# A change to a kernel

A Trainium2 kernel in raw Bass. Each change is traced through the code before it is run; then its result is given, and at the end why.

## The inputs

From the reference program:

~~~python
D_MODEL = 1024
BATCH = 1
SEQ = 256
DEPTH = 1
DEC_BATCH = 8
DEC_SEQ = 1
PAST_LEN = 2048
PAGE_SIZE = 128
SSD_HEADS = 16
SSD_HEADDIM = 64
SSD_D = SSD_HEADS * SSD_HEADDIM
SSD_GROUPS = 2
D_STATE = 128
CONV_W = 4
CONV_DIM = SSD_D + 2 * SSD_GROUPS * D_STATE
SSD_CHUNK = 64
HG_HEADS = 8
HG_DK = 128
HG_DV = 128
HG_D = HG_HEADS * HG_DV
HG_CHUNK = 32
D_MIX = SSD_D + HG_D
IN_SPLITS = (SSD_D, CONV_DIM, SSD_HEADS, HG_HEADS * HG_DK, HG_HEADS * HG_DK, HG_D, HG_D)
IN_COLS = sum(IN_SPLITS)
N_EGROUPS = 4
EXPERTS_PER_GROUP = 4
N_EXPERTS = N_EGROUPS * EXPERTS_PER_GROUP
EXPERT_FF = 512
TOP_K = 2
PLE_DIM = 256
EPS = 1e-6
kernel_name = 'hybrid_ssd_hgrn2_hmoe_decode_step'
~~~

The reference program's inputs, by name, type and shape:

~~~text
x_prompt: float32 [1, 256, 1024]
x_sample: float32 [8, 1, 1024]
state_ssm: float32 [1, 8, 16, 64, 128]
state_conv: float32 [1, 8, 3, 1536]
state_hgrn: float32 [1, 8, 8, 128, 128]
p_prompt: float32 [1, 1, 256, 256]
p_sample: float32 [1, 8, 1, 256]
norm_mix_w: float32 [1, 1024]
w_in: float32 [1, 1024, 6672]
conv_w: float32 [1, 4, 1536]
conv_b: float32 [1, 1536]
dt_bias: float32 [1, 16]
a_log: float32 [1, 16]
d_skip: float32 [1, 16]
ssd_norm_w: float32 [1, 1024]
lb_logits: float32 [2, 1024]
hg_norm_w: float32 [1, 1024]
w_out: float32 [1, 2048, 1024]
norm_ffn_w: float32 [1, 1024]
w_router_group: float32 [1, 1024, 4]
b_router_group: float32 [1, 4]
w_router_expert: float32 [1, 1024, 16]
b_router_expert: float32 [1, 4, 4]
w_exp_gate: float32 [1, 16, 1024, 512]
w_exp_up: float32 [1, 16, 1024, 512]
w_exp_down: float32 [1, 16, 512, 1024]
norm_ple_w: float32 [1, 1024]
w_ple_gate: float32 [1, 1024, 1024]
w_ple_proj: float32 [1, 256, 1024]
final_norm_w: float32 [1024]
~~~

## The kernel

This version passes the check below. Parts that the changes do not touch are left out, as marked.

~~~python
from contextlib import ExitStack
import concourse.bass as bass
import numpy as np
from concourse import mybir
ALU = mybir.AluOpType
ACT = mybir.ActivationFunctionType
AX = mybir.AxisListType
F32 = mybir.dt.float32
BF16 = mybir.dt.bfloat16
P = 128
D = 1024
NP_, NS = 256, 8
T = NP_ + NS
KT = D // P
# ... lines 15 to 52 left out
K_EPS = K_TOK + 3
# ... lines 54 to 82 left out
    def add(self, *name):
        self.at[name] = len(self.at)
# ... lines 85 to 108 left out
def make_jobs():
    a, v = JobList(), JobList()
    for ft in range(KT):
        a.add("xT", ft)
# ... lines 113 to 128 left out
    for tt in range(2):
        for half in range(2):
            v.add("xs", tt, half)
    for n in range(P_F - 4, P_V + 8):
        a.add("proj", n)
    for f in range(KT):
        v.add("y", f)
    for q in range(H // 4):
        for part in range(3):
            a.add("diff", q, part)
        if q == 2:
            for half in range(2):
                a.add("vs", half)
    for i in range(2):
        a.add("st", i)
    for tt in range(2):
        for half in range(2):
            a.add("vtok", tt, half)
    for h in range(HH):
        v.add("lv", h)
        v.add("off", h)
        if h:
            v.add("os", h - 1)
        if h == Y_NORM_AT:
            for g in range(G):
                a.add("yn", g)
        a.add("proj", P_Z + 2 * h)
        if h:
            for name in ("klt", "o", "sth"):
                a.add(name, h - 1)
        a.add("proj", P_Z + 2 * h + 1)
    for name in ("klt", "o", "sth"):
        a.add(name, HH - 1)
    v.add("os", HH - 1)
    v.add("ot")
    for h in range(HH):
        a.add("on", h)
    for c in range(KT):
        v.add("mix", c)
    a.add("norm", 1)
    v.add("rlog")
    v.add("rt")
    for tt in range(3):
        for half in range(2):
            a.add("ht", tt, half)
    v.add("cnt")
    v.add("idx")
    for i in range(2):
        v.add("tab", i)
    a.add("norm", 2)
    for c in range(KT):
        v.add("pg", c)
    a.add("norm", 3)
    v.add("sd")
    for tt in range(3):
        for half in range(2):
            (v if tt == 1 or (tt == 2 and half) else a).add("out", tt, half)
    return a, v
def build(nc, ins, outs, consts):
    ja, jv = make_jobs()
    ds = bass.ds
    def dram(name, shape):
        return nc.dram_tensor(name, shape, F32, kind="Internal").ap()
    bc_rows = dram("bc_rows", (NS, 2 * G * N))
    v_rows = dram("v_rows", (NS, HH * DV))
    h_rows = dram("h_rows", (T, D))
    pair_rows = dram("pair_rows", (TOP_K * T, D))
    h_halves = h_rows.rearrange("t (h c) -> (t h) c", h=2)
    pair_halves = pair_rows.rearrange("t (h c) -> (t h) c", h=2)
    w_in = ins["w_in"][0].rearrange("(k p) c -> p k c", p=P)
    w_out = ins["w_out"][0].rearrange("(k p) c -> p k c", p=P)
    w_pg = ins["w_ple_gate"][0].rearrange("(k p) c -> p k c", p=P)
    w_pp = ins["w_ple_proj"][0].rearrange("(k p) c -> p k c", p=P)
    ctx = ExitStack()
    with ctx:
        def sb(name, shape):
            return ctx.enter_context(nc.sbuf_tensor(name, shape, F32))
        def sem(name):
            return ctx.enter_context(nc.semaphore(name))
        K = sb("K", [P, K_N])
        ident = K[:, K_ID:K_ID + P]
        ones = K[:, K_ONES:K_ONES + P]
        eps = K[:, K_EPS:K_EPS + 1]
        xT = sb("xT", [P, KT, T])
        hT = sb("hT", [P, KT, T])
        sq = sb("sq", [P, KT, T])
        prm = sb("prm", [P, R_N + 8])
        rstd = sb("rstd", [P, 2, T])
        arena = sb("arena", [P, ARENA])
        used = [0]
        def carve(*shape, at=None):
            if at is not None:
                used[0] = at
            n = int(np.prod(shape))
            v = arena[:, used[0]:used[0] + n]
            used[0] += n
            assert used[0] <= ARENA, used[0]
            if len(shape) == 1:
                return v
            names = "abcd"[:len(shape)]
            return v.rearrange(f"p ({' '.join(names)}) -> p {' '.join(names)}",
                               **{c: s for c, s in zip(names, shape)})
        PR = carve(NPROJ, T)
        W = carve(2, 4096)
        smalls = carve(900)
        early = used[0]
# ... lines 235 to 335 left out
        sq_end = carve(KT, T)
# ... lines 337 to 377 left out
        chips = sb("chips", [P, 2])
# ... lines 379 to 384 left out
        bank = [ctx.enter_context(nc.psum_tensor(f"bank{i}", [P, 512], F32)) for i in range(8)]
        a_full, a_took = sem("a_full"), sem("a_took")
        v_full, v_took = sem("v_full"), sem("v_took")
# ... lines 388 to 395 left out
        sq_done, norm_done = sem("sq_done"), sem("norm_done")
        sq_sum, counting_ready, rv_ready = sem("sq_sum"), sem("counting_ready"), sem("rv_ready")
# ... lines 398 to 437 left out
        ld_pg, ld_pp, x_new = sem("ld_pg"), sem("ld_pp"), sem("x_new")
# ... lines 439 to 444 left out
        def _(eng):
# ... lines 446 to 451 left out
            for g, c in enumerate(starts):
# ... lines 453 to 455 left out
                if g >= 2:
                    eng.wait_ge(a_full, ja["proj", 4 * g - 5] + 1)
                eng.dma_start(W[:, g % 2].rearrange("p (k c) -> p k c", k=KT), w_in[:, :, c:c + 512]
                              ).then_inc(w_slot[g % 2], 16)
            def w_out_group(g):
                if g < 2:
                    eng.wait_ge(a_full, ja["proj", 4 * (11 + g) + 3] + 1)
                else:
                    eng.wait_ge(v_full, jv["mix", 2 * (g - 2) + 1] + 1)
# ... lines 465 to 501 left out
            eng.wait_ge(v_full, jv["os", HH - 1] + 1)
# ... lines 503 to 506 left out
            eng.wait_ge(v_full, jv["ot"] + 1)
# ... lines 508 to 514 left out
            eng.wait_ge(v_full, jv["mix", 5] + 1)
            load_up(2)
            load_down(3)
            eng.wait_ge(v_full, jv["mix", KT - 1] + 1)
# ... lines 519 to 580 left out
            for tt, (t0, n) in enumerate(TOK):
                if tt != 1:
                    eng.wait_ge(a_took, ja["out", tt, 1 if tt == 0 else 0] + 1)
                if tt:
                    eng.wait_ge(v_took, jv["out", tt, 1] + 1)
# ... lines 586 to 589 left out
        def _(eng):
# ... lines 591 to 597 left out
            eng.dma_start(rb[:, 0:4], ins["b_router_group"][0:1].to_broadcast([P, 4])).then_inc(ld_r, 16)
            eng.dma_start(rb[:, 4:20], ins["b_router_expert"][0:1].rearrange("o g e -> o (g e)").to_broadcast([P, E])
                          ).then_inc(ld_r, 16)
            eng.dma_start(outs[6][0, :, 0:2], ins["state_conv"][0, :, 1:3]).then_inc(store, 16)
            n_store = 1
            def s1_load(b):
                eng.dma_start(S1[:, b % 4], ins["state_ssm"][0, b].rearrange("h p n -> (h p) n")
                              .rearrange("(f q) n -> q f n", q=P)).then_inc(s1_in[b % 4], 16)
            def s1_store(b):
                eng.wait_ge(s1_new, KT * (b + 1))
                eng.dma_start(outs[5][0, b].rearrange("h p n -> (h p) n").rearrange("(f q) n -> q f n", q=P),
                              S1[:, b % 4]).then_inc(s1_out[b % 4], 16)
            def bc_load(b):
                eng.dma_start(BCb[b % 4], bc_rows[b:b + 1].to_broadcast([P, 2 * G * N])).then_inc(bcb_in[b % 4], 16)
            eng.wait_ge(w_slot[0], 16)
            for b in range(4):
                s1_load(b)
            eng.wait_ge(v_took, jv["bcs"] + 1)
            eng.dma_start(bc_rows, bcs[:, :]).then_inc(bcs_out, 16)
            eng.wait_ge(bcs_out, 16)
            for b in range(4):
                bc_load(b)
            eng.wait_ge(a_took, ja["tail", 2] + 1)
            eng.dma_start(outs[3][0, 0], tail[0:3]).then_inc(tail_out, 16)
            eng.dma_start(outs[6][0, :, 2], tail[3:11]).then_inc(tail_out, 16)
            for b in range(NS):
                if b + 4 < NS:
                    eng.wait_ge(s1_new, KT * (b + 1))
                    bc_load(b + 4)
                s1_store(b)
                if 1 <= b < NS - 3:
                    eng.wait_ge(s1_out[b - 1], 16)
                    s1_load(b + 3)
            def s2_load(b):
                eng.dma_start(S2[:, b % 2], ins["state_hgrn"][0, b].rearrange("h k v -> k h v")).then_inc(s2_in[b % 2], 16)
            def s2_store(b):
                eng.wait_ge(s2_new, HH * (b + 1))
                eng.dma_start(outs[7][0, b].rearrange("h k v -> k h v"), S2[:, b % 2]).then_inc(s2_out[b % 2], 16)
            def vb_load(b):
                eng.dma_start(vb[b % 2], v_rows[b:b + 1].to_broadcast([P, HH * DV])).then_inc(vb_in[b % 2], 16)
            fill = consts[:, K_N:K_N + ZEROS].rearrange("p (o t) -> p o t", o=1).to_broadcast([P, 8, ZEROS])
            eng.dma_start(pair_rows.rearrange("r d -> (r d)").rearrange("(p o t) -> p o t", p=P, o=8), fill
                          ).then_inc(zeroed, 16)
            for p in range(4):
                eng.wait_ge(s1_out[p], 16 * 2)
            for b in range(2):
                s2_load(b)
            eng.wait_ge(a_took, ja["vs", 1] + 1)
# ... lines 646 to 656 stand in the diff
                    vb_load(b + 2)
                    eng.wait_ge(v_full, jv["os", b] + 1)
                    eng.wait_ge(s2_out[b % 2], 16 * (b // 2 + 1))
                    s2_load(b + 2)
            eng.wait_ge(a_took, ja["sth", HH - 1] + 1)
            eng.dma_start(outs[4][0, 0].rearrange("h k v -> k h v"), stage_h).then_inc(store, 16)
            n_store += 1
            eng.wait_ge(store, 16 * n_store)
            eng.wait_ge(tail_out, 32)
            eng.wait_ge(st_out, 16)
            for p in range(2):
                eng.wait_ge(s2_out[p], 16 * 4)
            eng.memset(chips[:, 0:1], 0.0).then_inc(mixers_done, 1)
            eng.wait_ge(v_full, jv["mix", KT - 1] + 1)
            for p in range(2):
                eng.memset(xg[:, p], 0.0).then_inc(xg_clear, 1)
            def gather(m, t, base):
                p = t % 2
                if t >= 2:
                    eng.wait_ge(m.x_full, 2 * (t - 2) + 2)
                eng.indirect_dma_start(
                    out=o_xg[:, p], out_offset=None, in_=h_rows,
                    in_offset=bass.IndirectOffsetOnAxis(ap=row_of[:, 0, base + t:base + t + 1], axis=0),
                    bounds_check=T - 1, oob_is_err=False).then_inc(m.rows[p], 16)
            def scatter(m, t, base):
                p = t % 2
                eng.wait_ge(m.d_took, 2 * (t + 1))
                eng.indirect_dma_start(
                    out=pair_rows, out_offset=bass.IndirectOffsetOnAxis(ap=row_of[:, 1, base + t:base + t + 1], axis=0),
                    in_=o_ys[:, p], in_offset=None,
                    bounds_check=TOP_K * T - 1, oob_is_err=False).then_inc(m.sent[p], 16)
            def tokens(m, n, base):
                for t in range(n + 4):
                    if t < n:
                        gather(m, t, base)
                    if t >= 4:
                        scatter(m, t - 4, base)
            def gather_halves(t):
                p = t % 2
                if t >= 2:
                    eng.wait_ge(main.x_full, t - 1)
                at = row_of[:, 0, t:t + 1] if t else first_at[:, 0:1]
                eng.indirect_dma_start(
                    out=xg[:, p], out_offset=None, in_=h_halves,
                    in_offset=bass.IndirectOffsetOnAxis(ap=at, axis=0),
                    bounds_check=2 * T - 1, oob_is_err=False).then_inc(main.rows[p], 16)
            def scatter_halves(t):
                p = t % 2
                eng.wait_ge(main.d_took, t + 1)
                eng.indirect_dma_start(
                    out=pair_halves, out_offset=bass.IndirectOffsetOnAxis(ap=row_of[:, 1, t:t + 1], axis=0),
                    in_=ys[:, p], in_offset=None,
                    bounds_check=2 * TOP_K * T - 1, oob_is_err=False).then_inc(main.sent[p], 16)
            def move_tokens(first, stop):
                for t in range(first, stop):
                    if t == TAB0:
                        eng.wait_ge(tab_ready, 2)
                    if t < E:
                        gather_halves(t)
                    if t == 3:
                        eng.wait_ge(zeroed, 16)
                    if 3 <= t < SENT + 3:
                        scatter_halves(t - 3)
            eng.wait_ge(xg_clear, 2)
            eng.wait_ge(hrow_out, 48)
            eng.wait_ge(v_took, jv["idx"] + 1)
            gather_halves(0)
            eng.wait_ge(tab_ready, 1)
            move_tokens(1, CHECK + 3)
            crowded = eng.value_load(most[0:1, 0:1], min_val=0, max_val=T)
            with eng.If(crowded > CAP):
                eng.wait_ge(o_tab_took, 1)
                for p in range(2):
                    eng.wait_ge(main.sent[p], 16 * (CHECK // 2))
                tokens(over, 2 * E, E)
                for p in range(2):
                    eng.wait_ge(over.sent[p], 16 * E)
            move_tokens(CHECK + 3, SENT + 3)
            for p in range(2):
                eng.wait_ge(main.sent[p], 16 * ((SENT + 1 - p) // 2))
        @block.tensor
        def _(eng):
            mm = nc.tensor.matmul
            def bank_a(n):
                if not isinstance(n, int) or n >= 4:
                    eng.wait_ge(a_took, n - 3)
            def open_a(*name):
                n = ja[name]
                bank_a(n)
                return bank[n % 4]
            def open_v(*name):
                n = jv[name]
# ... lines 749 to 755 stand in the diff
                    mm(ps[:, 0:T], ones, x, start=True, stop=True).then_inc(a_full, 1)
                    return
# ... lines 758 to 764 stand in the diff
            for ft in range(KT):
                ps = open_a("xT", ft)
                for i, (t0, n) in enumerate(TOK):
                    if ft == 0:
                        eng.wait_ge(ld_x[i], 16)
                    last = nc.tensor.transpose(ps[:, t0:t0 + n], xtok[0:n, i, ft * P:(ft + 1) * P], ident[0:n, 0:n])
                last.then_inc(a_full, 1)
            def proj_tile(slot, j, first, n_bank, group=None):
                w = W[:, slot].rearrange("p (k c) -> p k c", k=KT)
                bank_a(first + j)
                ps = bank[(n_bank + j) % 4]
                for k in range(KT):
                    if group == 0 and j == 0:
                        eng.wait_ge(raw_ready, k + 1)
                    if group == 1 and j == 0:
                        eng.wait_ge(norm_done, k + 1)
                    x = RAW[:, k] if group == 0 else hT[:, k]
                    last = mm(ps[:, 0:T], w[:, k, j * P:(j + 1) * P], x, start=(k == 0), stop=(k == KT - 1))
                last.then_inc(a_full, 1)
            def proj_group(g):
                eng.wait_ge(w_slot[g % 2], 16 * (g // 2 + 1))
                for j in range(4):
                    n = ja["proj", 4 * g]
                    proj_tile(g % 2, j, n, n, g)
                    if g == 0 and j == 0:
                        eng.wait_ge(ld_prm, 16 * 8)
                        nc.tensor.transpose(open_v("prm")[:, 0:R_N], prow[0:R_N], ident[0:R_N, 0:R_N]).then_inc(v_full, 1)
                    if g == 0 and j == 1:
                        ps = open_v("norm", 0)
                        eng.wait_ge(first_sum, KT - 1)
                        mm(ps[:, 0:T], ones, sq[:, 0], start=True, stop=True).then_inc(v_full, 1)
            proj_group(0)
            eng.wait_ge(drow_ready, 1)
            nc.tensor.transpose(open_v("prmD")[:, 0:KT], drow[0:KT], ident[0:KT, 0:KT]).then_inc(v_full, 1)
            ps = open_v("cst")
            eng.wait_ge(ld_p, 32)
            for c in range(CT):
                last = nc.tensor.transpose(ps[:, 24 * c:24 * c + 24], crow[0:24, c * P:(c + 1) * P], ident[0:24, 0:24])
            last.then_inc(v_full, 1)
            for g in range(1, 3):
                proj_group(g)
            eng.wait_ge(ld_s, 48)
            ps = open_v("dt")
            for i, (t0, n) in enumerate(TOK):
                for k in range(KT):
                    last = mm(ps[0:n, H * i:H * i + H], hT[:, k, t0:t0 + n], wdt[:, k], start=(k == 0), stop=(k == KT - 1))
            last.then_inc(v_full, 1)
            proj_group(3)
            eng.wait_ge(silu_done, CT)
            ps = open_v("bcs")
            for j in range(4):
                last = nc.tensor.transpose(ps[0:NS, j * P:(j + 1) * P], CV[:, KT + j, NP_:T], ident)
            last.then_inc(v_full, 1)
            for g in range(G):
                ps = open_v("cb", g)
                mm(ps[:, 0:NP_], CV[:, KT + g, 0:P], CV[:, KT + G + g, 0:NP_], start=True, stop=True)
                mm(ps[:, NP_:384], CV[:, KT + g, P:NP_], CV[:, KT + G + g, P:NP_], start=True, stop=True
                   ).then_inc(v_full, 1)
            eng.wait_ge(dtx_ready, 2)
            ps = open_v("dts")
# ... lines 825 to 828 left out
            last.then_inc(v_full, 1)
            ps = open_a("btok")
# ... lines 831 to 834 left out
            last.then_inc(a_full, 1)
            ps = open_a("w")
# ... lines 837 to 840 left out
            mm(ps[:, 0:H], ones, av[:, 1], start=False, stop=True)
            mm(ps[:, H:2 * H], after, av[:, 1], start=True, stop=True)
            mm(ps[:, 2 * H:3 * H], after, av[:, 0], start=True, stop=True).then_inc(a_full, 1)
            for i in range(3):
                ps = open_a("tail", i)
                for j in range(4):
                    last = nc.tensor.transpose(ps[0:11, j * P:(j + 1) * P], PR[:, 4 * i + j, NP_ - 3:T], ident)
                last.then_inc(a_full, 1)
            for tt in range(2):
                for half in range(2):
                    ps = open_v("xs", tt, half)
# ... lines 852 to 854 left out
                    last.then_inc(v_full, 1)
# ... lines 856 to 862 left out
            def diff(q):
                heads = slice(4 * q, 4 * q + 4)
                eng.wait_ge(am_ready, 2)
                for part, (w, tile) in enumerate(((after, 0), (after, 1), (ones, 1))):
                    ps = open_a("diff", q, part)
                    mm(ps[:, :].rearrange("p (h l) -> p h l", h=4), w, AM[:, tile, heads], start=True, stop=True
                       ).then_inc(a_full, 1)
            def y_pair(f):
                ps = open_v("y", f)
# ... lines 872 to 878 left out
                last.then_inc(v_full, 1)
            def sample_values():
                for half in range(2):
                    ps = open_a("vs", half)
                    for j in range(4):
                        last = nc.tensor.transpose(ps[0:NS, j * P:(j + 1) * P], PR[:, P_V + 4 * half + j, NP_:T], ident)
                    last.then_inc(a_full, 1)
# ... lines 886 to 893 left out
            for i in range(2):
                ps = open_a("st", i)
# ... lines 896 to 900 left out
                last.then_inc(a_full, 1)
            for tt in range(2):
                for half in range(2):
                    ps = open_a("vtok", tt, half)
# ... lines 905 to 907 left out
                    last.then_inc(a_full, 1)
            for f in range(KT - 2, KT):
                y_pair(f)
            def levels(h):
                qk, hl = QK[h // 2 % 2], h % 2
                eng.wait_ge(qk_ready, 16 * (h // 2 + 1))
                ps = open_v("lv", h)
# ... lines 915 to 928 left out
                last.then_inc(v_full, 1)
                ps = open_v("off", h)
# ... lines 931 to 934 left out
                last.then_inc(v_full, 1)
            def decode_out(b):
                ps = open_v("os", b)
# ... lines 938 to 944 left out
                last.then_inc(v_full, 1)
            def decode_turn():
                ps = open_v("ot")
                eng.wait_ge(v_took, jv["os", HH - 1] + 1)
                for half in range(2):
                    last = nc.tensor.transpose(ps[:, DV * half:DV * half + DV], orow[:, DV * half:DV * half + DV], ident)
                last.then_inc(v_full, 1)
            def head_out(h):
                hl = h % 2
                hc = slice(h * P, (h + 1) * P)
                ps = open_a("klt", h)
# ... lines 956 to 958 left out
                last.then_inc(a_full, 1)
                ps = open_a("o", h)
                eng.wait_ge(v_took, jv["off", h] + 1)
                eng.wait_ge(at_moved, 2 * h + 2)
                mm(ps[:, 0:NP_], vtok[:, 0, hc], AT[:, hl, 0:NP_], start=True, stop=False, skip_group_check=True)
                mm(ps[:, P:NP_], vtok[:, 1, hc], AT[:, hl, NP_:384], start=False, stop=True, skip_group_check=True
                   ).then_inc(a_full, 1)
                ps = open_a("sth", h)
# ... lines 967 to 969 left out
                last.then_inc(a_full, 1)
            for h in range(HH):
# ... lines 972 to 974 left out
                if h == Y_NORM_AT:
                    for g in range(G):
                        ps = open_a("yn", g)
                        eng.wait_ge(sq_m, 1)
                        for j in range(4):
                            last = mm(ps[:, 0:T], ones, ysq[:, 4 * g + j], start=(j == 0), stop=(j == 3))
                        last.then_inc(a_full, 1)
# ... lines 982 to 992 left out
            def mix(c, ks):
                g = c // 2
                s = (13 + g) % 2
                if 0 in ks:
# ... lines 997 to 999 left out
                    ps = open_v("mix", c)
                ps = bank[4 + jv["mix", c] % 4]
# ... lines 1002 to 1007 left out
                if 15 in ks:
                    last.then_inc(v_full, 1)
# ... lines 1010 to 1013 left out
            for h in range(HH):
                ps = open_a("on", h)
                eng.wait_ge(sq_m, 2 + h // 4)
                mm(ps[:, 0:T], ones, osq[:, h], start=True, stop=True).then_inc(a_full, 1)
# ... lines 1018 to 1021 left out
            def router_part(k):
                ps = open_v("rlog") if k == 0 else bank[4 + jv["rlog"] % 4]
                eng.wait_ge(norm_done, KT + k + 1)
                last = mm(ps[0:20, 0:T], wr[:, k], hT[:, k], start=(k == 0), stop=(k == KT - 1))
                if k == KT - 1:
                    last.then_inc(v_full, 1)
            def turn_factors(ps, col):
                for i, (t0, n) in enumerate(TOK):
                    last = nc.tensor.transpose(ps[0:n, col + i:col + i + 1], rstd[0:1, 1, t0:t0 + n], ident[0:1, 0:1])
                return last
# ... lines 1032 to 1039 left out
            norm_sum(1, sq[:, 0])
            def h_row(i, half):
                t0, n = TOK[i]
                ps = open_a("ht", i, half)
                for j in range(4):
                    last = nc.tensor.transpose(ps[0:n, j * P:(j + 1) * P], hT[:, 4 * half + j, t0:t0 + n], ident)
                last.then_inc(a_full, 1)
            for half in range(2):
                h_row(0, half)
            ps = open_v("rt")
            eng.wait_ge(v_took, jv["rlog"] + 1)
# ... lines 1051 to 1053 left out
            turn_factors(ps, 60).then_inc(v_full, 1)
# ... lines 1055 to 1062 left out
            ps = open_v("cnt")
# ... lines 1064 to 1068 left out
            last.then_inc(v_full, 1)
            halves = [slice(CAP * c, CAP * c + CAP) for c in range(2)]
            ps = open_v("idx")
# ... lines 1072 to 1077 left out
            last.then_inc(v_full, 1)
            def table(name, first, turns):
                ps = open_v("tab", name)
# ... lines 1081 to 1086 left out
                last.then_inc(v_full, 1)
# ... lines 1088 to 1093 left out
            keep_busy(bank[4 + jv["tab", 0] % 4], 3)
# ... lines 1095 to 1197 left out
            def halves_act(t):
# ... lines 1199 to 1202 left out
                else:
                    eng.wait_ge(v_took, jv["tab", 1] + 1)
# ... lines 1205 to 1258 left out
                eng.wait_ge(acc_ready, 3)
                for ft in range(KT):
                    ps = open_sum(first + ft)
                    for i, (t0, n) in enumerate(TOK):
                        last = nc.tensor.transpose(ps[:, t0:t0 + n], pairs[0:n, i, 0, ft * P:(ft + 1) * P], ident[0:n, 0:n])
                    last.then_inc(sum_full, 1)
            eng.wait_ge(a_took, ja["ht", 2, 1] + 1)
            halves_rows(0)
            def turns(first, stop):
                for t in range(first, stop):
                    halves_gate_up(t)
                    if t == 0:
                        table(1, TAB0, E)
                    halves_rows(t + 1)
                    if t > first:
                        halves_down(t - 1)
                    halves_act(t)
                    if 1 <= t <= PLE_JOBS:
                        ple_job(t - 1)
                if stop == E - 1:
                    add_late()
                halves_down(stop - 1)
            turns(0, CHECK)
            eng.wait_ge(ple_took, PLE_JOBS)
            eng.wait_ge(tab_ready, 1)
            crowded = eng.value_load(most[0:1, 0:1], min_val=0, max_val=T)
            with eng.If(crowded > CAP):
                eng.wait_ge(main.d_took, CHECK)
                eng.wait_ge(main.t_took, CHECK)
                over_table(bank[4])
                eng.wait_ge(o_tab_took, 1)
                experts(over, 2 * E)
            turns(CHECK, E - 1)
            halves_gate_up(E - 1)
            add_pairs(KT)
            halves_act(E - 1)
            halves_down(E - 1)
            add_last(2 * KT)
            eng.wait_ge(sum_took, 3 * KT - 3)
            eng.wait_ge(ld_pg, 32)
            for c in range(KT):
                w = WP[:, c // 4].rearrange("p (k c) -> p k c", k=KT)
                ps = open_v("pg", c)
                for k in range(KT):
                    if c == 0:
                        eng.wait_ge(norm_done, 2 * KT + k + 1)
                    last = mm(ps[:, 0:T], w[:, k, (c % 4) * P:(c % 4 + 1) * P], hT[:, k], start=(k == 0), stop=(k == KT - 1))
                last.then_inc(v_full, 1)
# ... lines 1307 to 1327 stand in the diff
            activation = nc.scalar.activation
            def full(*name):
                n = ja[name]
                eng.wait_ge(a_full, n + 1)
                return bank[n % 4]
            eng.dma_start(mrow[0:KT], ins["norm_mix_w"][0].rearrange("(c p) -> c p", p=P)).then_inc(ld_mix, 16)
            for r, name, rows in ((R_CW, "conv_w", 48), (R_CB, "conv_b", 12), (R_SN, "ssd_norm_w", 8),
                                  (R_HN, "hg_norm_w", 8), (R_FFN, "norm_ffn_w", 8),
                                  (R_PLE, "norm_ple_w", 8)):
                src = ins[name][0]
                src = (src.rearrange("k (c p) -> (k c) p", p=P) if name == "conv_w"
                       else src.rearrange("(c p) -> c p", p=P))
                eng.dma_start(prow[r:r + rows], src).then_inc(ld_prm, 16)
            eng.dma_start(prow[R_FIN:R_FIN + 8], ins["final_norm_w"].rearrange("(c p) -> c p", p=P)).then_inc(ld_prm, 16)
            eng.dma_start(prow[R_LB:R_LB + 16], ins["lb_logits"].rearrange("r (c p) -> (r c) p", p=P)).then_inc(ld_prm, 16)
            eng.wait_ge(table_in, 1)
            activation(chips[:, 1:2], chips[:, 1:2], ACT.Sqrt)
            def root(k):
                activation(rstd[:, 1], full("norm", k)[:, 0:T], ACT.Sqrt, scale=1.0 / D, bias=eps).then_inc(a_took, 1)
            def square(c, sem_, count, to=sq):
                eng.wait_ge(sem_, count)
                activation(to[:, c], xT[:, c], ACT.Square).then_inc(sq_done, 1)
            for ft in range(KT):
                activation(xT[:, ft], full("xT", ft)[:, 0:T], ACT.Copy).then_inc(a_took, 1)
            for ft in range(KT):
                square(ft, a_took, ft + 1)
            eng.wait_ge(ld_kr, 16)
            eng.wait_ge(v_full, jv["norm", 0] + 1)
            eng.wait_ge(v_took, jv["prm"] + 1)
            activation(rstd[:, 1], bank[4 + jv["norm", 0] % 4][:, 0:T], ACT.Sqrt, scale=1.0 / D, bias=eps).then_inc(v_took, 1)
            eng.wait_ge(lb_in, 2)
            activation(lbt, lbt, ACT.Exp).then_inc(lb_exp, 1)
            eng.wait_ge(ld_s, 48)
            activation(aneg, alog, ACT.Exp).then_inc(lb_exp, 1)
            def proj(n, func=ACT.Copy):
                activation(PR[:, n], full("proj", n)[:, 0:T], func).then_inc(a_took, 1)
            def conv_silu(c):
                eng.wait_ge(conv_done, c + 1)
                activation(CV[:, c], CV[:, c], ACT.Silu).then_inc(silu_done, 1)
            for n in range(CT):
                if n >= 4:
                    eng.wait_ge(a_took, ja["proj", 3] + 1)
                    proj(n)
                if n >= 2:
                    conv_silu(n - 2)
            for c in (CT - 2, CT - 1):
                conv_silu(c)
            eng.wait_ge(sp, 1)
# ... lines 1376 to 1391 left out
            eng.wait_ge(v_full, jv["dts"] + 1)
# ... lines 1393 to 1412 left out
            for q in range(H // 4):
                if q == 1:
                    eng.wait_ge(tail_out, 32)
                if q >= 2:
                    eng.wait_ge(v_full, jv["y", 2 * (q - 2) + 1] + 1)
# ... lines 1418 to 1433 left out
            eng.wait_ge(v_full, jv["y", KT - 1] + 1)
# ... lines 1435 to 1444 left out
            def head_take(h):
# ... lines 1446 to 1450 left out
                if h == 0:
                    eng.wait_ge(v_took, jv["y", KT - 1] + 1)
# ... lines 1453 to 1456 left out
            for h in range(HH):
                if h == Y_NORM_AT:
                    eng.wait_ge(y_raw, 1)
                    activation(ysq, PR[:, 0:KT], ACT.Square).then_inc(sq_m, 1)
                    for g in range(G):
                        activation(rstd[:, g], full("yn", g)[:, 0:T], ACT.Ln, scale=1.0 / (SD // G), bias=eps
# ... lines 1463 to 1472 left out
            eng.wait_ge(v_took, jv["ot"] + 1)
# ... lines 1474 to 1476 left out
            for h in range(HH):
                activation(ms[:, h], full("on", h)[:, 0:T], ACT.Ln, scale=1.0 / DV, bias=eps).then_inc(a_took, 1)
# ... lines 1479 to 1481 left out
            for c in range(KT):
                square(c, v_took, jv["mix", c] + 1)
# ... lines 1484 to 1512 left out
                silu(m, n - 1, 1)
                turned_act(m, n - 1, 1)
            def halves_turned(t):
                p = t % 2
                eng.wait_ge(main.x_full, t + 1)
                activation(xgT[:, p].rearrange("p k c -> p (k c)"), bank[2 + p][:, :], ACT.Copy).then_inc(main.x_took, 1)
            def halves_silu(t):
                p = t % 2
                eng.wait_ge(main.gu_full, t + 1)
                if t >= 2:
                    eng.wait_ge(main.mul_done, t - 1)
                activation(sil[:, p], bank[p][:, 0:FF // 2], ACT.Silu).then_inc(main.silu_done, 1)
            def halves_turned_act(t):
                p = t % 2
                eng.wait_ge(main.t_full, t + 1)
                activation(actT[:, p].rearrange("p k c -> p (k c)"), bank[5][:, 0:2 * P], ACT.Copy
                           ).then_inc(main.t_took, 1)
            def ple_take(n):
                eng.wait_ge(ple_full, n + 1)
                activation(pT[:, n] if n < 2 else ple_in[n - 2], bank[4][:, 0:T], ACT.Copy).then_inc(ple_took, 1)
            eng.wait_ge(rtok_ready, 2)
            for i, (t0, n) in enumerate(TOK):
                for half in range(2):
                    activation(htok[0:n, i].rearrange("p (h q j) -> p q h j", h=2, j=4)[:, 64 * half:64 * half + 64],
                               full("ht", i, half)[0:n, :].rearrange("p (q h j) -> p q h j", h=2, j=4),
                               ACT.Copy, scale=rtok[0:n, 0, i:i + 1]).then_inc(a_took, 1)
                eng.wait_ge(a_took, ja["ht", i, 1] + 1)
                eng.dma_start(h_rows[t0:t0 + n], htok[0:n, i]).then_inc(hrow_out, 16)
            eng.wait_ge(r_in, 1)
            activation(rs[:, 1], rs[:, 0], ACT.Exp).then_inc(r_exp, 1)
            eng.wait_ge(r_in, 2)
            activation(rs[:, 9], rs[:, 8], ACT.Exp).then_inc(r_exp, 1)
            halves_turned(0)
            for t in range(E):
                if t == CHECK:
                    eng.wait_ge(tab_ready, 1)
                    crowded = eng.value_load(most[0:1, 0:1], min_val=0, max_val=T)
                    with eng.If(crowded > CAP):
                        experts(over, 2 * E)
                halves_silu(t)
                if t + 1 < E:
                    halves_turned(t + 1)
                halves_turned_act(t)
                if 1 <= t <= PLE_JOBS:
                    ple_take(t - 1)
            for n in range(KT):
                square(n, sum_took, 2 * KT + n + 1, sq_end)
            root(2)
# ... lines 1561 to 1569 stand in the diff
            for i in (0, 2):
                t0, n = TOK[i]
                for half in range(2 if i == 0 else 1):
                    activation(ostage[0:n, i, 512 * half:512 * half + 512], full("out", i, half)[0:n, :],
                               ACT.Copy, scale=rtok[0:n, 1, i:i + 1]).then_inc(a_took, 1)
        @block.vector
        def _(eng):
            own = {dve: 0, o_dve: 0}
            def link(ins_, chain=dve):
                own[chain] += 1
                ins_.then_inc(chain, 1)
                eng.wait_ge(chain, own[chain])
            def full(*name):
                n = jv[name]
                eng.wait_ge(v_full, n + 1)
                return bank[4 + n % 4]
            def took(*name):
                eng.wait_ge(v_took, jv[name] + 1)
            def tt(out, a, b, op=ALU.mult):
                return nc.vector.tensor_tensor(out, a, b, op)
            def ts(out, a, s1, op0, s2=None, op1=None):
                if op1 is None:
                    return nc.vector.tensor_scalar(out, a, s1, None, op0)
                return nc.vector.tensor_scalar(out, a, s1, s2, op0, op1)
            def stt(out, a, s, b, op0, op1):
                return nc.vector.scalar_tensor_tensor(out, a, s, b, op0, op1)
            def col(r):
                return prm[:, r:r + 1]
            def spread(x, n):
                rows = x.shape[0]
                return x.rearrange("p (h o) -> p h o", o=1).to_broadcast([rows, x.shape[1], n])
            def weighted(c, job, row):
                took(job, c)
                ts(hT[:, c], xT[:, c], col(row + c), ALU.mult).then_inc(norm_done, 1)
            def token_factors(k, ps):
                nc.vector.reciprocal(rtok[0:NS, k, 2:3], ps[0:NS, 2:3]).then_inc(rtok_ready, 1)
                return nc.vector.reciprocal(rtok[:, k, 0:2], ps[:, 0:2])
            nc.vector.memset(chips[:, 1:2], 1.0).then_inc(table_in, 1)
            nc.vector.tensor_copy(mixw, full("mixw")[:, 0:KT]).then_inc(v_took, 1)
            took("mixw")
            for ft in range(KT):
                eng.wait_ge(a_took, ja["xT", ft] + 1)
                ts(RAW[:, ft], xT[:, ft], mixw[:, ft:ft + 1], ALU.mult).then_inc(raw_ready, 1)
            for ft in range(1, KT):
                eng.wait_ge(sq_done, ft + 1)
                if ft > 1:
                    eng.wait_ge(first_sum, ft - 1)
# ... lines 1617 to 1621 left out
            def first_take(n):
                eng.wait_ge(a_full, ja["proj", n] + 1)
# ... lines 1624 to 1736 left out
            def tree(pair, first=0, stop=8):
# ... lines 1738 to 1742 left out
                if pair >= 2 and first == 0:
                    eng.wait_ge(v_full, jv["off", 2 * pair - 3] + 1)
# ... lines 1745 to 1764 left out
                if stop == 8:
                    if pair >= 2:
                        eng.wait_ge(a_full, ja["klt", 2 * pair - 3] + 1)
# ... lines 1768 to 1787 left out
            eng.wait_ge(a_full, ja["st", 1] + 1)
# ... lines 1789 to 1837 left out
            for h in range(HH):
                mask(h)
                if h >= 2:
                    eng.wait_ge(a_full, ja["o", h - 2] + 1)
# ... lines 1842 to 1888 left out
            def add_square(n, k=1, x=sq, tiles=range(KT)):
                eng.wait_ge(sq_done, k * KT + n + 1)
# ... lines 1891 to 1893 left out
            for c in range(KT):
                tt(xT[:, c], xT[:, c], full("mix", c)[:, 0:T], ALU.add).then_inc(v_took, 1)
# ... lines 1896 to 2073 left out
            def sum_add(n, ft):
# ... lines 2075 to 2077 left out
                tt(xT[:, ft], xT[:, ft], SUM_BANK[n % 4][:, 0:T], ALU.add).then_inc(sum_took, 1)
            def weigh(n):
                eng.wait_ge(sum_took, 2 * KT + n + 1)
                ts(hT[:, n], xT[:, n], col(R_PLE + n), ALU.mult).then_inc(norm_done, 1)
# ... lines 2082 to 2084 left out
            took("tab", 1)
            row_numbers(E - TAB0, TAB0, dve).then_inc(tab_ready, 1)
            eng.wait_ge(tab_ready, 2)
            for t in range(1, CHECK):
                halves_mul(t)
                halves_result(t - 1)
            halves_result(CHECK - 1)
            eng.wait_ge(tab_ready, 1)
            crowded = eng.value_load(most[0:1, 0:1], min_val=0, max_val=T)
            with eng.If(crowded > CAP):
                over_one_hots()
                eng.wait_ge(o_tab, 1)
                link(tables(bank[4], 2 * E, E), o_dve)
                row_numbers(2 * E, E, o_dve).then_inc(o_tab_took, 1)
                eng.wait_ge(o_tab_took, 1)
                for p in range(2):
                    eng.wait_ge(main.sent[p], 16 * (CHECK // 2))
                experts(over, 2 * E, E)
            eng.wait_ge(ple_full, PLE_JOBS)
            late_rows()
            halves_mul(CHECK)
            for t in range(CHECK + 1, E - 1):
                halves_mul(t)
                halves_result(t - 1)
            for n in range(KT):
                sum_add(n, LATE_ORDER[n])
            last_result(E - 2)
            eng.wait_ge(pair_in, 64)
            for i in range(3):
                n = TOK[i][1]
                tt(pairs[0:n, i, 0], pairs[0:n, i, 0], pairs[0:n, i, 1], ALU.add).then_inc(acc_ready, 1)
            halves_mul(E - 1)
            for ft in range(KT):
                sum_add(KT + ft, ft)
            last_result(E - 1)
            for n in range(KT):
                sum_add(2 * KT + n, n)
                if n:
                    weigh(n - 1)
            weigh(KT - 1)
            for c in range(1, KT):
                add_square(c, 2, sq_end)
            eng.wait_ge(a_took, ja["norm", 2] + 1)
            link(nc.vector.reciprocal(rstd[:, 0], rstd[:, 1]))
            def gate_in(c):
                tt(gs[:, c % 2], full("pg", c)[:, 0:T], rstd[:, 0]).then_inc(v_took, 1)
            def add_ple(c):
                eng.wait_ge(gs_out, c + 1)
# ... lines 2133 to 2138 stand in the diff
                if c >= 2:
                    add_square(c - 1, 3, sq_end)
                add_ple(c)
            token_factors(1, full("sd")).then_inc(v_took, 1)
            took("sd")
            for half in range(2):
                ts(ostage[:, 1, 512 * half:512 * half + 512], full("out", 1, half)[:, :], rtok[:, 1, 1:2], ALU.mult
                   ).then_inc(v_took, 1)
            eng.wait_ge(rtok_ready, 3)
            ts(ostage[0:NS, 2, 512:1024], full("out", 2, 1)[0:NS, :], rtok[0:NS, 1, 2:3], ALU.mult).then_inc(v_took, 1)
_INS = ["x_prompt", "x_sample", "state_ssm", "state_conv", "state_hgrn", "p_prompt", "p_sample", "norm_mix_w",
        "w_in", "conv_w", "conv_b", "dt_bias", "a_log", "d_skip", "ssd_norm_w", "lb_logits", "hg_norm_w",
        "w_out", "norm_ffn_w", "w_router_group", "b_router_group", "w_router_expert", "b_router_expert",
        "w_exp_gate", "w_exp_up", "w_exp_down", "norm_ple_w", "w_ple_gate", "w_ple_proj", "final_norm_w"]
_OUTS = [(1, NP_, D), (NS, 1, D), (1, 1, H, HD, N), (1, 1, 3, CONV), (1, 1, HH, DK, DV),
         (1, NS, H, HD, N), (1, NS, 3, CONV), (1, NS, HH, DK, DV)]
def kernel(**inputs):
    import concourse.bacc as bacc
    from concourse.bass_utils import run_bass_kernel_spmd
    nc = bacc.Bacc("TRN2", target_bir_lowering=False, num_devices=1, dynamic_dma_scratch_size=SCRATCH)
    arrays, ins = {}, {}
    for name in _INS:
        x = np.ascontiguousarray(inputs[name])
        arrays[f"in_{name}"] = x
        ins[name] = nc.dram_tensor(f"in_{name}", x.shape, mybir.dt.from_np(x.dtype), kind="ExternalInput").ap()
    arrays["constants"] = constants()
    consts = nc.dram_tensor("constants", (P, K_N + ZEROS), F32, kind="ExternalInput").ap()
    outs = [nc.dram_tensor(f"out_{i}", shape, F32, kind="ExternalOutput").ap() for i, shape in enumerate(_OUTS)]
    build(nc, ins, outs, consts)
    r = run_bass_kernel_spmd(nc, [arrays], core_ids=[0])
    return tuple(r.results[0][f"out_{i}"] for i in range(len(_OUTS)))
~~~

## The check

Each version is built for the chip and then run in the instruction-level simulator with its race detector on. The run must end, and the outputs must be finite and agree with the reference within bounds. A version can fail by a data race, a semaphore race, a deadlock, NaN or inf, wrong values, a read of memory that it has not written, or a refusal by the build. The simulator fills memory that was never written with NaN and refuses most reads of bytes that still belong to an earlier tile.

## Change 1, to the kernel above

~~~diff
--- before.py
+++ after.py
@@ -646,11 +646,11 @@
             eng.dma_start(v_rows, vss).then_inc(vs_out, 16)
             eng.wait_ge(vs_out, 16)
             vb_load(0)
-            eng.wait_ge(v_took, jv["y", KT - 1] + 1)
-            vb_load(1)
             eng.wait_ge(a_took, ja["st", 1] + 1)
             eng.dma_start(outs[2][0, 0].rearrange("h p n -> (h p) n").rearrange("(f q) n -> q f n", q=P),
                           stage).then_inc(st_out, 16)
+            eng.wait_ge(v_took, jv["y", KT - 1] + 1)
+            vb_load(1)
             for b in range(NS):
                 s2_store(b)
                 if b + 2 < NS:
@@ -749,7 +749,7 @@
                 if n >= 4:
                     eng.wait_ge(v_took, n - 3)
                 return bank[4 + n % 4]
-            def norm_sum(k, x):
+            def norm_sum(k, x, jobs=1):
                 ps = open_a("norm", k)
                 if k < 3:
                     eng.wait_ge(sq_sum, k * (KT - 1))
@@ -758,7 +758,7 @@
                 eng.wait_ge(sq_sum, k * (KT - 1) - 1)
                 mm(ps[:, 0:T], ones, x, start=True, stop=False)
                 eng.wait_ge(sq_done, (k + 1) * KT)
-                mm(ps[:, 0:T], ones, sq_end[:, KT - 1], start=False, stop=True).then_inc(a_full, 1)
+                mm(ps[:, 0:T], ones, sq_end[:, KT - 1], start=False, stop=True).then_inc(a_full, jobs)
             eng.wait_ge(ld_k, 16)
             eng.wait_ge(ld_mix, 16)
             nc.tensor.transpose(open_v("mixw")[:, 0:KT], mrow[0:KT], ident[0:KT, 0:KT]).then_inc(v_full, 1)
@@ -1307,21 +1307,21 @@
                 if c == 1:
                     eng.wait_ge(sum_took, 3 * KT)
                     norm_sum(2, sq_end[:, 0])
-            norm_sum(3, sq_end[:, 0])
             def out_row(ps, i, half):
                 t0, n = TOK[i]
                 eng.wait_ge(norm_done, 3 * KT + 4 * half + 4)
                 for j in range(4):
                     last = nc.tensor.transpose(ps[0:n, j * P:(j + 1) * P], fT[:, 4 * half + j, t0:t0 + n], ident)
                 return last
-            for half in range(2):
-                out_row(open_a("out", 0, half), 0, half).then_inc(a_full, 1)
+            out_row(open_a("out", 0, 0), 0, 0)
+            out_row(open_v("out", 1, 0), 1, 0)
+            out_row(open_a("out", 2, 0), 2, 0)
+            norm_sum(3, sq_end[:, 0], 2)
             ps = open_v("sd")
             eng.wait_ge(a_took, ja["norm", 3] + 1)
-            turn_factors(ps, 0).then_inc(v_full, 1)
-            for half in range(2):
-                out_row(open_v("out", 1, half), 1, half).then_inc(v_full, 1)
-            out_row(open_a("out", 2, 0), 2, 0).then_inc(a_full, 1)
+            turn_factors(ps, 0).then_inc(v_full, 2)
+            out_row(open_a("out", 0, 1), 0, 1).then_inc(a_full, 2)
+            out_row(open_v("out", 1, 1), 1, 1).then_inc(v_full, 1)
             out_row(open_v("out", 2, 1), 2, 1).then_inc(v_full, 1)
         @block.scalar
         def _(eng):
@@ -1561,9 +1561,9 @@
             for c in range(KT):
                 eng.wait_ge(v_took, jv["pg", c] + 1)
                 activation(gs[:, c % 2], gs[:, c % 2], ACT.Sigmoid).then_inc(gs_out, 1)
-                if c == KT - 1:
-                    activation(chips[:, 1:2], eps, ACT.Sqrt)
-                square(c, x_new, c + 1, sq_end)
+                if c < KT - 1:
+                    square(c, x_new, c + 1, sq_end)
+            activation(chips[:, 1:2], eps, ACT.Sqrt)
             root(3)
             eng.wait_ge(rtok_ready, 3)
             eng.wait_ge(v_took, jv["sd"] + 1)
@@ -2133,6 +2133,8 @@
                 link(tt(gs[:, c % 2], gs[:, c % 2], ple_in[c]))
                 tt(xT[:, c], xT[:, c], gs[:, c % 2], ALU.add).then_inc(x_new, 1)
                 eng.wait_ge(x_new, c + 1)
+                if c == KT - 1:
+                    tt(sq_end[:, c], xT[:, c], xT[:, c]).then_inc(sq_done, 1)
                 ts(fT[:, c], xT[:, c], col(R_FIN + c), ALU.mult).then_inc(norm_done, 1)
             for c in range(KT):
                 gate_in(c)
~~~

### Trace

**Step 1. Hunks, in order.**
- Pool queue: the `stage` store, behind `a_took` for `st` 1, now precedes the wait on `v_took` for `y` 7 and `vb_load(1)`. Touches `vb[1]`, `stage`, `st_out`.
- `norm_sum` gains `jobs=1`. Its last matmul for `k` 3 increments `a_full` by `jobs`.
- Tensor tail: `out` (0,0), (1,0) and (2,0) are transposed before `norm_sum(3, ..., 2)`; `sd` increments `v_full` by 2; `out` (0,1) increments `a_full` by 2; `out` (1,1) and (2,1) increment `v_full` by 1.
- Scalar: squares only for `c` 0 to 6; the dummy `Sqrt` into `chips[:, 1:2]` moves after the loop.
- Vector: `add_ple(7)` writes `sq_end[:, 7]` and increments `sq_done`.

**Step 2. Can the Pool move deadlock?** `vb_load(1)` now also waits for `st` 1 to be taken. Could that take depend on `vb[1]`? On the tensor queue the order is `st`, `vtok`, then `y_pair(6)` and `y_pair(7)`. With `st` 0 as job s, `vtok` (1,1) is job s+5, and `open_a` makes it wait for `a_took` ≥ s+2, so both `st` jobs are taken before `y` 7 is computed. The old code issued `vb_load(1)` only after `y` 7 was taken. The `st` take therefore never needed `vb[1]`, and no cycle forms. The wait for `y` 7 still stands directly before `vb_load(1)`, so whatever it protects stays protected. The `stage` store keeps its `a_took` wait, and `st_out` still receives one increment of 16.

**Step 3. Job numbers and banks.** `make_jobs` is unchanged. Let N be `norm` 3: `out` (0,0) is N+1, (0,1) is N+2, (2,0) is N+3, and `norm` 2 is N-1. Let S be `sd`: `pg` 7 is S-1, and `out` (1,0), (1,1), (2,1) are S+1, S+2, S+3. Jobs N to N+3 occupy four different banks of 0 to 3; S to S+3 occupy four different banks of 4 to 7. Opening out of number order therefore makes no two of these share a bank.

**Step 4. Are the banks free when opened early?** `out` (0,0) waits for `a_took` ≥ N-2, and `out` (2,0) for ≥ N, which `root(2)` supplies. `out` (1,0) waits for `v_took` ≥ S-2, meaning `pg` 5 (job S-3, the same bank) has been taken. Expert work also used banks 0 to 3 out of numbering; does anything still read there? `out_row` waits for `norm_done` ≥ 28 before its first transpose. That count needs `add_ple(3)`, which the vector queue reaches after waiting for `a_took` of `norm` 2. `root(2)` comes after every expert step on the scalar queue, and the vector's expert and `sum_add` work comes earlier on its own queue with its counts consumed. Those banks are idle.

**Step 5. Does the early wait for 28 hang the tensor queue?** Before the tail, all eight `pg` tiles and `norm_sum(2)` at `c == 1` have been issued. Vector trip 0 runs `gate_in(0)`, scalar runs the sigmoid, `add_ple(0)` raises `x_new` to 1, and scalar squares. Trip 3 brings `norm_done` to 24+4 = 28. None of these needs further tensor work. Half 0 reads `fT` 0 to 3, exactly those written. Half 1 waits for 32.

**Step 6. `a_full` by hand.** Before the tail it is N. The last matmul of `norm_sum(3)` adds 2, giving N+2. `out` (2,0) and `out` (0,0) were issued before it, and the PSUM page of the Trainium skill states that matmuls start and complete in program order, so both have landed. `root(3)` waits for N+1, and `full("out", 0, 0)` for N+2: covered. `out` (0,1) adds 2, giving N+4; the scalar waits for N+3 and then N+4, with (2,0) long complete. No wait is met by an increment that precedes its data.

**Step 7. `v_full` by hand.** Before: S. `sd` adds 2, giving S+2, with `out` (1,0) already complete. Then S+3 at (1,1) and S+4 at (2,1). The vector waits for S+1, S+2, S+3 and S+4 in that order. `open_v("sd")` needs S-3, (1,1) needs S-1 and (2,1) needs S, all from `gate_in`. The takes and the final stores keep their order.

**Step 8. Is an increment of 2 on a tensor instruction legal?** The Trainium skill's overview lists compute semaphores as incrementing by 1, alongside 16 for DMA. No printed passing line adds 2 from an engine. The `then_inc` call does take an amount, but whether a larger compute amount is refused is not shown by any printed line. This remains a residual doubt rather than a shown fault.

**Step 9. `sq_done` with two incrementers.** It starts norm 3 at 24. Scalar adds seven for `c` 0 to 6, reaching 31. Vector adds one in `add_ple(7)`. Can a wait be met by the wrong engine? `add_square(c - 1, 3, sq_end)` waits for 24+n+1; the largest is n = 6, at 31, and it stands on the vector queue before `add_ple(7)`. The vector's increment therefore follows its own sight of 31. The tensor wait for `(k + 1) * KT` = 32 needs all eight. Each threshold has one way of being met.

**Step 10. The new write to `sq_end[:, 7]`.** Its input `xT[:, 7]` is ready: `eng.wait_ge(x_new, c + 1)` at 8 stands just before it. Both inputs are the same SBUF slice, so no quadrant mismatch exists. The old contents were the norm 2 square; `add_square(7, 2)` read them, the tensor waited for `sq_sum` 14, scalar took `norm` 2, and vector waited for that `a_took`. Write after read is ordered. For norm 3, `sq_sum` has 14 plus six sums (n 1 to 6) = 20, matching `k * (KT - 1) - 1`. The second matmul then adds slice 7 into the open group; nothing else writes that bank between, so its written bits survive.

**Step 11. Scalar queue.** Without `square(7)` the scalar lacks the wait for `x_new` 8, but `root(3)` waits for `a_full` N+1, behind `sq_done` 32. `rstd[:, 1]` is rewritten there after the vector's reciprocal was waited for by `link`, ahead of the sums feeding norm 3. `turn_factors` waits for `a_took` N+1. The dummy `Sqrt` reads `eps` and writes `chips[:, 1:2]`, which no printed later line reads.

**Step 12. Weighing.** Counts, banks and orders all agree. The riskiest new access is the tensor read of `sq_end[:, 7]` written by the vector, closed by `eng.wait_ge(sq_done, (k + 1) * KT)`. The remaining doubt is the increment of 2, which could only surface as a build refusal. A pass is forecast.

Verdict before the run: it passes the check (chance of passing: 88 in 100).

### Result

The version passed the check. It also gave the right result on a Trainium2 chip.

## Why change 1 passed

A near version failed with a data race:

~~~text
PsumBankConflict: PSUM bank conflict (core 0): PE WRITE(bank3) and the earlier Activation READ(bank3) both use PSUM bank 3, partitions 0-31, and nothing orders them: the earlier instruction is Activation instruction #410 and engine PE is only synchronized with Activation instructions through #407.
Prior Instruction I-4786 : ACT Activation wait:S[a_full]>=128 out=[dt.float32@rstd_set+264:[[528, 128], [1, 264]]] in=[dt.float32@bank3_set:[[512, 128], [1, 264]], dt.float32@K_set+2055:[[2057, 128], [1, 1]], 0.0009765625, 0] func=ActivationFunctionType.Sqrt  update:S[a_took]++1
[cut]
~~~

From that version to this one:

~~~diff
--- before.py
+++ after.py
@@ -180,8 +180,7 @@
         v.add("pg", c)
     a.add("norm", 3)
-    for half in range(2):
-        if half:
-            v.add("sd")
-        for tt in range(3):
+    v.add("sd")
+    for tt in range(3):
+        for half in range(2):
             (v if tt == 1 or (tt == 2 and half) else a).add("out", tt, half)
     return a, v
@@ -751,5 +750,5 @@
                     eng.wait_ge(v_took, n - 3)
                 return bank[4 + n % 4]
-            def norm_sum(k, x):
+            def norm_sum(k, x, jobs=1):
                 ps = open_a("norm", k)
                 if k < 3:
@@ -760,5 +759,5 @@
                 mm(ps[:, 0:T], ones, x, start=True, stop=False)
                 eng.wait_ge(sq_done, (k + 1) * KT)
-                mm(ps[:, 0:T], ones, sq_end[:, KT - 1], start=False, stop=True).then_inc(a_full, 1)
+                mm(ps[:, 0:T], ones, sq_end[:, KT - 1], start=False, stop=True).then_inc(a_full, jobs)
             eng.wait_ge(ld_k, 16)
             eng.wait_ge(ld_mix, 16)
@@ -1315,12 +1314,12 @@
                     last = nc.tensor.transpose(ps[0:n, j * P:(j + 1) * P], fT[:, 4 * half + j, t0:t0 + n], ident)
                 return last
-            out_row(open_a("out", 0, 0), 0, 0).then_inc(a_full, 1)
-            out_row(open_v("out", 1, 0), 1, 0).then_inc(v_full, 1)
-            out_row(open_a("out", 2, 0), 2, 0).then_inc(a_full, 1)
-            norm_sum(3, sq_end[:, 0])
+            out_row(open_a("out", 0, 0), 0, 0)
+            out_row(open_v("out", 1, 0), 1, 0)
+            out_row(open_a("out", 2, 0), 2, 0)
+            norm_sum(3, sq_end[:, 0], 2)
             ps = open_v("sd")
             eng.wait_ge(a_took, ja["norm", 3] + 1)
-            turn_factors(ps, 0).then_inc(v_full, 1)
-            out_row(open_a("out", 0, 1), 0, 1).then_inc(a_full, 1)
+            turn_factors(ps, 0).then_inc(v_full, 2)
+            out_row(open_a("out", 0, 1), 0, 1).then_inc(a_full, 2)
             out_row(open_v("out", 1, 1), 1, 1).then_inc(v_full, 1)
             out_row(open_v("out", 2, 1), 2, 1).then_inc(v_full, 1)
~~~

The weak point is `a_full` as a running count. `root(3)` reads its bank once `a_full` passes the number of job `norm` 3, whichever matmul raised the count. That rule comes from the code: `full` waits for n+1 on a shared counter.

Here `out_row(open_a("out", 0, 0), 0, 0)` and the (2,0) row are issued before `norm_sum(3, ..., 2)` and carry no increment. With `norm` 3 as job N, `a_full` stays at N until the sum's last matmul adds `jobs` = 2. `root(3)`'s N+1 and `out` (0,0)'s N+2 are then both backed by finished data, because the PSUM page has matmuls complete in program order. `turn_factors(ps, 0).then_inc(v_full, 2)` does the same for `sd` and `out` (1,0).

The near version put `.then_inc(a_full, 1)` on `out` (0,0) ahead of the sum, so N+1 was reached too early. The message shows a Sqrt with scale 0.0009765625 (1/1024), waiting for `a_full` >= 128 and reading bank 3. That fits job 127, since 127 % 4 = 3. The printed jobs ahead of `norm` 3 on this counter, with the 52 projection tiles that follow from `IN_SPLITS`, number 127, so the read is `root(3)`. The PE write is not named; it is likely a `norm_sum(3)` matmul, with PE synchronised only through Activation #407 while the read is #410.

The trace in hindsight. Step 6 decided it: N, then N+2, then N+4, with both early rows issued before the increment that announces them; step 7 does the same from S to S+4. Steps 9 and 10 recount correctly: seven scalar squares reach 31, the vector's own makes 32, and `sq_sum` is 14 + 6 = 20. The pass settles step 8's doubt: an increment of 2 on a tensor instruction was built, simulated and gave the right result on the chip. Steps 2, 4 and 10 lean partly on left-out lines: the `st` take, part of the expert work, and the body of `add_square`.

To carry over. When jobs that share one counting semaphore are issued out of their number order, check that no increment lifts the count past a job whose data is not yet written; folding each early job's increment into the last matmul of the job issued last among those it overtook keeps the count honest, as here (0,0) goes with `norm` 3 and (2,0) with `out` (0,1).
